# A change to a kernel

A Trainium2 kernel in Tile for eight cores. Each change is traced through the code before it is run; then its result is given, and at the end why.

## The inputs

From the reference program:

~~~python
D_MODEL = 1024
BATCH = 1
SEQ = 1024
DEPTH = 1
CONV_CH = D_MODEL
CONV_K = 31
HEAD_DIM = 128
N_HEADS = D_MODEL // HEAD_DIM
DELTA_W = N_HEADS * HEAD_DIM
SHORT_CONV = 5
N_DIR = 2
CHUNK = 64
D_FF = -(-8 * D_MODEL // (3 * 256)) * 256
PLE_DIM = 256
NORM_EPS = 1e-6
LN_EPS = 1e-5
IN_SIZES = (CONV_CH, CONV_CH, DELTA_W, DELTA_W, DELTA_W, DELTA_W,
            N_DIR * N_HEADS, N_DIR * N_HEADS, D_MODEL, D_MODEL)
IN_TOTAL = sum(IN_SIZES)
kernel_name = "hybrid_conformer_gdn_parallel_block"
_drawn_inputs = setup_float32
def setup_float32(seed: int = 0) -> dict:
    key = jax.random.key(0)
    ks = jax.random.split(key, 32)
    f32 = jnp.float32
    def nrm(k, shape, fan_in):
        return jax.random.normal(k, shape, f32) * (fan_in ** -0.5)
    def gain(k, shape):
        return 1.0 + 0.05 * jax.random.normal(k, shape, f32)
    def small(k, shape):
        return 0.01 * jax.random.normal(k, shape, f32)
    a_log = jnp.log(jax.random.uniform(ks[10], (DEPTH, N_DIR, N_HEADS), f32, 1.0, 16.0))
    dt = jnp.exp(jax.random.uniform(ks[11], (DEPTH, N_DIR, N_HEADS), f32,
                                    float(np.log(1e-3)), float(np.log(1e-1))))
    dt_bias = dt + jnp.log(-jnp.expm1(-dt))
    return {
        "x": jax.random.normal(ks[0], (BATCH, SEQ, D_MODEL), f32),
        "p": jax.random.normal(ks[1], (DEPTH, BATCH, SEQ, PLE_DIM), f32),
        "g_mix": gain(ks[2], (DEPTH, D_MODEL)),
        "w_in": nrm(ks[3], (DEPTH, D_MODEL, IN_TOTAL), D_MODEL),
        "conv_dw_w": nrm(ks[4], (DEPTH, CONV_K, CONV_CH), CONV_K),
        "conv_dw_b": small(ks[5], (DEPTH, CONV_CH)),
        "conv_ln_g": gain(ks[6], (DEPTH, CONV_CH)),
        "conv_ln_b": small(ks[7], (DEPTH, CONV_CH)),
        "w_conv_out": nrm(ks[8], (DEPTH, CONV_CH, D_MODEL), CONV_CH),
        "qkv_conv_w": nrm(ks[9], (DEPTH, SHORT_CONV, 3 * DELTA_W), SHORT_CONV),
        "a_log": a_log,
        "dt_bias": dt_bias,
        "delta_norm_g": gain(ks[12], (DEPTH, HEAD_DIM)),
        "w_delta_out": nrm(ks[13], (DEPTH, DELTA_W, D_MODEL), DELTA_W),
        "w_o": nrm(ks[14], (DEPTH, D_MODEL, D_MODEL), D_MODEL),
        "g_ffn": gain(ks[15], (DEPTH, D_MODEL)),
        "w_gate_up": nrm(ks[16], (DEPTH, D_MODEL, 2 * D_FF), D_MODEL),
        "w_down": nrm(ks[17], (DEPTH, D_FF, D_MODEL), D_FF),
        "g_pl": gain(ks[18], (DEPTH, D_MODEL)),
        "w_pl_gate": nrm(ks[19], (DEPTH, D_MODEL, D_MODEL), D_MODEL),
        "w_pl_proj": nrm(ks[20], (DEPTH, PLE_DIM, D_MODEL), PLE_DIM),
        "g_pl_proj": gain(ks[21], (DEPTH, D_MODEL)),
        "g_final": gain(ks[22], (D_MODEL,)),
    }
def setup_float32(seed=0):
    import zlib
    import numpy as np
    out = dict(_drawn_inputs(seed))
    spreads = {}
    factors = {'conv_dw_b': 8.0,
     'conv_ln_g': 2.96,
     'conv_ln_b': 28.544,
     'delta_norm_g': 4.071,
     'g_pl': 25.42,
     'g_pl_proj': 9.307,
     'g_ffn': 2.696}
    for name, (base, spread) in spreads.items():
        noise = np.random.default_rng([zlib.crc32(name.encode()), seed]).standard_normal(out[name].shape)
        drawn = base * np.exp(spread * noise) if base else spread * noise
        out[name] = __import__('jax').numpy.asarray(drawn.astype(out[name].dtype))
    for name, factor in factors.items():
        out[name] = (out[name] * factor).astype(out[name].dtype)
    return out
def setup_inputs():
    return {k: jnp.asarray(v).astype(jnp.bfloat16) for k, v in setup_float32(0).items()}
~~~

## The kernel

This version passes the check below. Parts that the changes do not touch are left out, as marked.

~~~python
import random
from contextlib import ExitStack
from concourse import mybir, bass
from concourse.libnrt import PhysicalAddress, get_dma_mask_from_physical, logical_to_physical_core_id
from concourse.masks import make_identity
BF = mybir.dt.bfloat16
F32 = mybir.dt.float32
I32 = mybir.dt.int32
A = mybir.AluOpType
ACTF = mybir.ActivationFunctionType
R = ("core_a", "core_b", "hbm")
def input_shard_spec():
    return {
        "conv_dw_w": (None, None, R),
        "conv_dw_b": (None, R),
        "a_log": (None, None, R),
        "dt_bias": (None, None, R),
        "p": (None, None, R, None),
    }
KB = 1024
LIVES = {}
def _life(names, size, a, b):
    for n in names.split():
        LIVES[n] = (size, a, b)
# ... lines 25 to 117 left out
_life("vraw", 2 * KB, 1, 4)
_life("wsa wsb wz hT", 2 * KB, 0, 6)
LIVES["hT"] = (16 * KB, 0, 6)
_life("Xc", 8448, 4, 7)
_life("cpad", 2112, 4, 7)
_life("wsa wsb wz zs", 2 * KB, 0, 7)
_life("zs", 2 * KB, 4, 7)
LIVES["hT"] = (16 * KB, 0, 7)
_life("raw0 raw1 tb", 2 * KB, 1, 6)
_life("tb", 2 * KB, 4, 6)
_life("sendc", 2 * KB, 4, 7)
_life("sendg", 4 * KB, 4, 8)
_life("gotc", 2 * KB, 5, 8)
_life("gotg", 4 * KB, 5, 8)
_life("osq oz dg", 2 * KB, 7, 7)
_life("ident4", KB, 0, 7)
_life("rr", 2 * KB, 7, 7)
del LIVES["rr"], LIVES["send1"], LIVES["got1"]
_life("ptok pT", 512, 10, 10)
_life("wpp", 4 * KB, 10, 10)
_life("gpp", 2 * KB, 10, 10)
_life("gfin", 2 * KB, 10, 12)
_life("plr scr3", 4 * KB, 10, 10)
_life("pl", 4 * KB, 10, 12)
_life("rB", 512, 9, 10)
del LIVES["raw2"], LIVES["raw3"], LIVES["raw4"]
WEND = [8] * 4 + [9] * 2 + [10] * 11 + [11] * 6 + [12] * 2
WSTART = []
BUDGET = 192 * KB
LIMIT = 184 * KB
def _starts():
    use = [sum(v[0] for v in LIVES.values() if v[1] <= p <= v[2]) for p in range(14)]
    lo = 2
    for i in range(25):
        while lo < WEND[i] and any(use[p] + 8 * KB > LIMIT for p in range(lo, WEND[i] + 1)):
            lo += 1
        WSTART.append(lo)
        for p in range(lo, WEND[i] + 1):
            use[p] += 8 * KB
        LIVES[f"w{i}"] = (8 * KB, lo, WEND[i])
_starts()
def _place():
    rnd = random.Random(1)
    for attempt in range(400):
        key = {n: (v[0] * (1 + v[2] - v[1])) * (1.0 if attempt == 0 else rnd.uniform(0.3, 1.7)) for n, v in LIVES.items()}
        done, off, top = [], {}, 0
        for n in sorted(LIVES, key=lambda n: (-key[n], n)):
            sz, a, b = LIVES[n]
            sz = -(-sz // 64) * 64
            busy = sorted((o, o + s) for o, s, a2, b2 in done if not (b2 < a or b < a2))
            o = 0
            for lo, hi in busy:
# ... lines 170 to 178 left out
class ActSets:
    def __init__(self, tc):
        self.tc, self.nc = tc, tc.nc
        self.prev_load = None
        self.cur = []
    def _dep(self, later, earlier):
        self.tc.add_manual_dep(
            later.ins, earlier.ins.name,
            mybir.DependencyInfo(mybir.DependencyClass.NoSync, mybir.DependencyReason.DATA),
            reason="activation table order")
    def switch(self, name):
        ld = self.nc.scalar.preload_act_table_set(name)
        for i in self.cur:
            self._dep(ld, i)
        if self.prev_load is not None and not self.cur:
            self._dep(ld, self.prev_load)
        self.prev_load = ld
        self.cur = []
    def __call__(self, out, in_, func, **kw):
        i = self.nc.scalar.activation(out=out, in_=in_, func=func, **kw)
        if self.prev_load is not None:
            self._dep(i, self.prev_load)
        self.cur.append(i)
        return i
def kernel(tc, ins, outs):
    nc = tc.nc
    G8 = [list(range(8))]
    sp, act, dve, pool_e, pe = nc.sync, nc.scalar, nc.vector, nc.gpsimd, nc.tensor
    pid = nc.sync.partition_id()
    LNEXP, SILU = "natural_log_exp_and_others", "silu_and_others"
    st = ActSets(tc)
# ... lines 210 to 212 left out
    with es:
        const = es.enter_context(tc.sbuf_pool(name="const", bufs=1))
        ps = es.enter_context(tc.psum_pool(name="ps", bufs=6))
        big = es.enter_context(tc.sbuf_pool(name="big", bufs=1))
        offs = _place()
        def T(name, shape, dt, bufs=1):
            if name in offs:
                return big.tile(shape, dt, name=name, tag=name, bufs=bufs, offset=offs[name])
            return const.tile(shape, dt, name=name, tag=name, bufs=bufs)
        def bank(dt=F32, tag="g", shape=None):
            return ps.tile(shape or [128, 512], dt, tag=tag, bufs={"g": 5, "f": 2, "s": 1}[tag], name=tag)
        xs_in = [T(f"x{i}", [128, 1024], BF) for i in range(8)]
        gmixb = T("gmixb", [128, 1024], BF)
        prm_rows = T("prm_rows", [80, 128], BF)
        dtb = T("dtb", [128, 2], BF)
        alb = T("alb", [128, 2], BF)
        def seg(off, name):
            t = T(name, [128, 8, 128], BF)
            sp.dma_start(out=t[:], in_=wi[:, bass.ds(pid * 128 + off, 128)].rearrange("(k p) c -> p k c", p=128))
            return t
# ... lines 233 to 242 left out
        for s in range(3):
            sp.dma_start(out=prm_rows[32 + 5 * s:37 + 5 * s, :], in_=ins["qkv_conv_w"][0][:, bass.ds(pid * 128 + 1024 * s, 128)])
        sp.dma_start(out=prm_rows[31:32, :], in_=ins["conv_dw_b"][:, :])
        sp.dma_start(out=prm_rows[47:48, :], in_=ins["delta_norm_g"][:, :])
        for nm, r0 in (("conv_ln_g", 48), ("conv_ln_b", 56), ("g_ffn", 64), ("g_pl", 72)):
            sp.dma_start(out=prm_rows[r0:r0 + 8, :], in_=ins[nm][0].rearrange("(k c) -> k c", c=128))
        sp.dma_start(out=wab[:], in_=wi[:, 6144:6176].rearrange("(k p) c -> p k c", p=128))
        sp.dma_start(out=dtb[:], in_=ins["dt_bias"][0].rearrange("d o -> (d o)").partition_broadcast(128))
        sp.dma_start(out=alb[:], in_=ins["a_log"][0].rearrange("d o -> (d o)").partition_broadcast(128))
        sp.dma_start(out=tap_rows[0:7, :, :], in_=ins["conv_dw_w"][0][0:28, :].rearrange("(m j) c -> m j c", j=4))
        sp.dma_start(out=tap_rows[7:8, 0:3, :], in_=ins["conv_dw_w"][0][28:31, :].rearrange("(m j) c -> m j c", j=3))
        wv = seg(4096, "wv")
        wz = seg(5120, "wz")
        wgb = seg(1024, "wgb")
        wga = seg(0, "wga")
        wsa = seg(6176, "wsa")
        wsb = seg(7200, "wsb")
        H = [slice(0, 512), slice(512, 1024)]
        W = {}
        def behind(first, later):
            tc.add_manual_dep(later.ins, first.ins.name, mybir.DependencyInfo(mybir.DependencyClass.NoSync, mybir.DependencyReason.DATA), reason="issue order")
        def gate(i, dep):
            if dep is not None:
                tc.add_manual_dep(i.ins, dep.ins.name, mybir.DependencyInfo(mybir.DependencyClass.Sync, mybir.DependencyReason.DATA), reason="load behind an exchange")
        def stage(n, dep=None):
            for i in range(25):
                if WSTART[i] != n:
                    continue
                t = T(f"w{i}", [128, 4096], BF)
                if i < 6 or i >= 23:
                    name = ["w_conv_out", "w_delta_out", "w_o"][i // 2] if i < 6 else "w_pl_gate"
                    hf = i % 2 if i < 6 else i - 23
                    v = t[:].rearrange("p (k n) -> p k n", k=8)
                    gate(sp.dma_start(out=v, in_=ins[name][0][:, hf * 512:(hf + 1) * 512].rearrange("(k p) n -> p k n", p=128)), dep)
                elif i < 17:
                    c = i - 6
                    v = t[:].rearrange("p (k g n) -> p k g n", k=8, g=2)
                    for g in range(2):
                        gate(sp.dma_start(out=v[:, :, g, :], in_=ins["w_gate_up"][0][:, g * 2816 + c * 256: g * 2816 + (c + 1) * 256].rearrange("(k p) n -> p k n", p=128)), dep)
                else:
                    c = i - 17
                    m = 4 if c < 5 else 2
                    v = t[:].rearrange("p (k n) -> p k n", k=4)
                    gate(sp.dma_start(out=v[:, 0:m, :], in_=ins["w_down"][0][c * 512:c * 512 + m * 128, :].rearrange("(k p) n -> p k n", p=128)), dep)
                W[i] = v
        identb = const.tile([128, 128], BF, name="identb")
        make_identity(nc, identb[:])
        identf = const.tile([128, 128], F32, name="identf")
        pool_e.tensor_copy(out=identf[:], in_=identb[:])
        onesb = const.tile([128, 128], BF, name="onesb")
        dve.memset(onesb[:], 1.0)
        onesd = const.tile([128, 128], BF, name="onesd")
        dve.memset(onesd[:], 1.0 / 1024.0)
        onesf = const.tile([128, 128], F32, name="onesf")
        dve.memset(onesf[:], 1.0)
        cst = const.tile([128, 4], F32, name="cst")
        dve.memset(cst[:, 0:1], 1e-6)
        dve.memset(cst[:, 1:2], 1e-5)
        dve.memset(cst[:, 2:3], 1.0)
        dve.memset(cst[:, 3:4], -0.5)
        def rpow(out, in_):
            pool_e.tensor_scalar(out=out, in0=in_, scalar1=1e-6, scalar2=None, op0=A.add)
            pool_e.tensor_tensor(out=out, in0=out, in1=cst[:, 3:4], op=A.pow)
        ms = T("ms", [128, 8], F32)
        rinv = T("rinv", [128, 8], F32)
        hT = T("hT", [128, 8, 1024], BF)
        scr = T("scr", [128, 1024], BF)
        scr2 = T("scr2", [128, 1024], BF)
        st.switch(LNEXP)
        for i2 in range(0, 8, 2):
            for i in (i2, i2 + 1):
                if i % 2 == 0:
                    act.activation(out=scr[:], in_=xs_in[i][:], func=ACTF.Square, scale=1.0 / 32.0, accum_out=ms[:, i:i + 1])
                else:
                    dve.scalar_tensor_tensor(out=scr2[:], in0=xs_in[i][:], scalar=1.0 / 1024.0, in1=xs_in[i][:], op0=A.mult, op1=A.mult, accum_out=ms[:, i:i + 1])
            st(rinv[:, i2:i2 + 2], ms[:, i2:i2 + 2], ACTF.Ln, bias=cst[:, 0:1])
            st(rinv[:, i2:i2 + 2], rinv[:, i2:i2 + 2], ACTF.Exp, scale=-0.5)
            for i in (i2, i2 + 1):
                dve.tensor_scalar(out=xs_in[i][:], in0=xs_in[i][:], scalar1=rinv[:, i:i + 1], scalar2=None, op0=A.mult)
                dve.tensor_tensor(out=xs_in[i][:], in0=xs_in[i][:], in1=gmixb[:], op=A.mult)
                tp = bank(BF, "g", [128, 8, 128])
                for k in range(8):
                    pe.transpose(tp[:, k, :], xs_in[i][:, k * 128:(k + 1) * 128], identb[:])
                act.copy(out=hT[:, :, i * 128:(i + 1) * 128], in_=tp[:])
        pp = bank(BF, "s", [128, 112])
        pe.transpose(pp[:, 0:80], prm_rows[:], identb[0:80, 0:80])
        tap2 = T("tap2", [8, 4, 4, 32], BF)
        pool_e.tensor_copy(out=tap2[:], in_=tap_rows[:].rearrange("p j (c i) -> p c j i", c=4))
        for c in range(4):
            pe.transpose(pp[:, 80 + c * 8:88 + c * 8], tap2[:, c].rearrange("p j i -> p (j i)"), identb[0:8, 0:8])
        prm = const.tile([128, 80], F32, name="prm")
        dve.tensor_copy(out=prm[:], in_=pp[:, 0:80])
# ... lines 335 to 337 left out
        for t in range(15):
            dve.tensor_scalar(out=dsc[:, t, :], in0=identb[:], scalar1=prm[:, 32 + t:33 + t], scalar2=None, op0=A.mult)
        ij = T("ij", [128, 128], I32)
        pool_e.iota(ij[:], pattern=[[-1, 128]], base=0, channel_multiplier=1)
# ... lines 342 to 348 left out
        NEG = -30000.0
# ... lines 350 to 367 left out
        stage(1)
        def proj(w, hf, tag="g"):
            o = bank(tag=tag)
            for k in range(8):
                pe.matmul(o[:], w[:, k, :], hT[:, k, hf * 512:(hf + 1) * 512], start=(k == 0), stop=(k == 7))
            return o
# ... lines 374 to 377 left out
        U = T("U", [128, 4, 8], F32)
# ... lines 379 to 384 left out
        AU = T("AU", [128, 4, 8], F32)
# ... lines 386 to 394 left out
        GG = bank(F32, "s", [128, 4, 8])
# ... lines 396 to 398 left out
        GS = T("GS", [128, 4, 8], F32)
# ... lines 400 to 412 left out
        for hf in range(2):
# ... lines 414 to 427 left out
        for hf in range(2):
            act.copy(out=pads[2][:, 2 + hf * 512:514 + hf * 512], in_=proj(wv, hf, "f")[:])
        for hf in range(2):
# ... lines 431 to 436 left out
        raws = []
# ... lines 438 to 468 left out
        with tc.high_priority(offset=4000):
# ... lines 470 to 477 left out
            XP = T("XPt", [128, 5, 2, 8], F32)
# ... lines 479 to 489 left out
            EX = T("EX", [128, 5, 16], F32)
            st(EX[:].rearrange("p a b -> p (a b)"), XP[:].rearrange("p a b c -> p (a b c)"), ACTF.Exp)
            RC = T("RC", [128, 3, 2, 16], BF)
# ... lines 493 to 498 left out
            RCT = T("RCT", [96, 128], BF)
            rct_copy = dve.tensor_copy(out=RCT[:], in_=rtp[:])
        stage(3)
        with tc.high_priority(offset=4000):
# ... lines 503 to 506 left out
            KQ = T("KQ", [128, 16, 2, 128], BF)
            for g in range(4):
                pool_e.tensor_copy(out=Xg[g][:].rearrange("p a b c -> p (a b) c"), in_=identb[:].unsqueeze(1).broadcast_to([128, 8, 128]))
            for kind in (0, 1):
                for hf in range(2):
# ... lines 512 to 516 left out
                    for d in range(2):
# ... lines 518 to 523 left out
                        E = T("E", [128, 512], BF, bufs=2)
# ... lines 525 to 531 left out
        with tc.high_priority(offset=4000):
            st(vtok[:], vraw[:], ACTF.Silu)
        stage(4)
        with tc.high_priority(offset=4000):
            for l in range(7):
                b = 1 << l
                for g in range(4):
# ... lines 539 to 542 left out
                    P = Pb[g][l % 2]
# ... lines 544 to 553 left out
                for g in range(4):
# ... lines 555 to 558 left out
                    P = Pb[g][l % 2]
# ... lines 560 to 568 left out
                    if l < 6:
                        (dve.tensor_copy if g == 3 else act.copy)(out=x4[:, 0, :, f, :], in_=o4[:, 0])
                    (dve.tensor_copy if g == 1 else act.copy)(out=x4[:, 1, :, s_, :], in_=o4[:, 1])
        with tc.high_priority(offset=4000):
            VK = T("VK", [128, 16, 2, 128], BF)
            DQ = T("DQ", [128, 16, 128], BF)
            for j in range(16):
                c = j % 8
                behind(rct_copy, dve.tensor_scalar(out=VK[:, j, 0, :], in0=vtok[:, c, :], scalar1=EX[:, 4, j:j + 1], scalar2=None, op0=A.mult))
                behind(rct_copy, dve.tensor_scalar(out=VK[:, j, 1, :], in0=ktok[:, c, :], scalar1=EX[:, 0, j:j + 1], scalar2=-1.0, op0=A.mult, op1=A.mult))
                behind(e_exp[3], act.activation(out=KQ[:, j, 0, :], in_=ktok[:, c, :], func=ACTF.Copy, scale=EX[:, 2, j:j + 1]))
                pool_e.tensor_scalar(out=DQ[:, j, :], in0=identb[:], scalar1=EX[:, 1, j:j + 1], scalar2=None, op0=A.mult)
        zs = T("zs", [128, 1024], BF)
        cpad = T("cpad", [128, 1056], BF)
        pool_e.memset(cpad[:, 0:15], 0.0)
        pool_e.memset(cpad[:, 1039:1056], 0.0)
        sendc = T("sendc", [128, 8, 128], BF)
        sendg = T("sendg", [128, 8, 2, 128], BF)
        send2 = T("send2", [128, 8, 128], BF)
        tb = T("tb", [128, 1024], BF)
        st(tb[:], raws[0][:], ACTF.Tanh, scale=0.5)
        dve.scalar_tensor_tensor(out=cpad[:, 15:1039], in0=tb[:], scalar=1.0, in1=raws[1][:], op0=A.add, op1=A.mult)
        Xc = T("Xc", [128, 4, 1056], BF)
        for c in range(4):
            for j in range(4):
                sp.dma_start(out=Xc[32 * j:32 * j + 32, c, 0:1052], in_=cpad[32 * c:32 * c + 32, j:j + 1052])
        for hf in range(2):
            st(zs[:, H[hf]], proj(wz, hf, "f")[:], ACTF.Silu)
        dve.tensor_scalar(out=zs[:], in0=zs[:], scalar1=prm[:, 47:48], scalar2=None, op0=A.mult)
        for hf in range(2):
            o = bank(tag="f")
            for m in range(8):
                for c in range(4):
                    pe.matmul(o[32 * c:32 * c + 32, :], wcv[:, c * 8 + m, :], Xc[:, c, 4 * m + hf * 512:4 * m + hf * 512 + 512], start=(m == 0), stop=(m == 7), tile_position=(0, 32 * c))
            dve.tensor_scalar(out=sendc[:, hf * 4:hf * 4 + 4, :], in0=o[:].rearrange("p (a b) -> p a b", a=4), scalar1=prm[:, 31:32], scalar2=None, op0=A.add)
        stage(5)
        xown = T("xown", [128, 1024], BF)
        sp.dma_start(out=xown[:], in_=x[bass.ds(pid * 128, 128), :])
        gotc = T("gotc", [128, 8, 128], BF)
        with tc.collective(replica_groups=G8, shared_outs=[gotc[:]], sems=1) as cc:
            (r,) = cc.sems
            n = cc.remote_dma_broadcast_einops(gotc[:], sendc[:], remote_sem=r, rearrange="R P S F -> S P R F")
            cc.wait_inc(r, n, acquire=[gotc[:]])
        for g, w in ((0, wsa), (1, wsb)):
            for hf in range(2):
                st(sendg[:, hf * 4:hf * 4 + 4, g, :], proj(w, hf, "f")[:].rearrange("p (a b) -> p a b", a=4), ACTF.Tanh, scale=0.5)
        cv = gotc[:]
        mp = bank(F32, "f", [128, 128])
        for k in range(8):
            pe.matmul(mp[:], onesd[:], gotc[:, k, :], start=(k == 0), stop=(k == 7))
        xc = T("xc", [128, 8, 128], BF)
        dve.tensor_tensor(out=xc[:], in0=cv, in1=mp[:].unsqueeze(1).broadcast_to([128, 8, 128]), op=A.subtract)
        xsq = T("xsq", [128, 8, 128], BF)
        dve.tensor_tensor(out=xsq[:], in0=xc[:], in1=xc[:], op=A.mult)
        vp = bank(F32, "f", [128, 1])
        for k in range(8):
            pe.matmul(vp[:], xsq[:, k, :], onesd[:, 0:1], start=(k == 0), stop=(k == 7))
        vcol = T("vcol", [128, 2], F32)
        rsd = T("rsd", [128, 128], F32)
        dve.tensor_scalar(out=vcol[:, 0:1], in0=vp[:], scalar1=1e-5, scalar2=None, op0=A.add)
        pool_e.tensor_tensor(out=vcol[:, 1:2], in0=vcol[:, 0:1], in1=cst[:, 3:4], op=A.pow)
        dve.tensor_scalar(out=rsd[:], in0=identf[:], scalar1=vcol[:, 1:2], scalar2=None, op0=A.mult)
        rp = bank(F32, "f", [128, 128])
        pe.matmul(rp[:], onesf[:], rsd[:], start=True, stop=True)
        dve.tensor_tensor(out=xc[:], in0=xc[:], in1=rp[:].unsqueeze(1).broadcast_to([128, 8, 128]), op=A.mult)
        cn = T("cn", [128, 8, 128], BF)
        for k in range(8):
            st(cn[:, k, :], xc[:, k, :], ACTF.Silu, scale=prm[:, 48 + k:49 + k], bias=prm[:, 56 + k:57 + k])
        t1 = T("t1", [128, 8, 128], F32)
        yT = T("yT", [128, 8, 128], BF)
        first_mm = {}
        def chmajor(w, src, hf, tag="g"):
            o = bank(tag=tag)
            for n4 in range(4):
                for k in range(8):
                    mm = pe.matmul(o[:, n4 * 128:(n4 + 1) * 128], W[w[hf]][:, k, n4 * 128:(n4 + 1) * 128], src[:, k, :], start=(n4 == 0 and k == 0), stop=(k == 7), skip_group_check=True)
                    first_mm.setdefault(w[hf], mm)
            return o[:].rearrange("p (a b) -> p a b", a=4)
        for hf in range(2):
            act.copy(out=t1[:, hf * 4:hf * 4 + 4, :], in_=chmajor((0, 1), cn, hf, "f"))
        stage(6)
        with tc.high_priority(offset=4000):
            UW = T("UW", [128, 16, 2, 128], BF)
            AQ = T("AQ", [128, 16, 2, 128], BF)
            order = []
            for i in range(4):
                order += [(0, 2 * i), (1, 6 - 2 * i)]
            def make_aq(n, d, c):
                j = d * 8 + c
                o2 = bank()
                o2v = o2[:].rearrange("p (e a b) -> p e a b", e=2, a=2)
                for e in range(2):
                    pe.matmul(o2v[:, e, 1], qtok[:, c + e, :], DQ[:, j + e, :], start=(e == 0), stop=False, skip_group_check=True)
                for e in range(2):
                    pe.matmul(o2v[:, e], UW[:, j + e, 1, :], KQ[:, j + e], start=False, stop=True, skip_group_check=True)
                (dve.tensor_copy if n % 2 else act.copy)(out=AQ[:, j:j + 2], in_=o2v)
            for n, (d, c) in enumerate(order):
                j = d * 8 + c
                g, m = d * 2 + c // 4, c % 4
                o = bank()
                for e in range(2):
                    pe.matmul(o[:, e * 256:(e + 1) * 256], Xg[g][:, 1, m + e, :], VK[:, j + e].rearrange("p a b -> p (a b)"), start=(e == 0), stop=True, skip_group_check=True)
                ov = o[:].rearrange("p (e a b) -> p e a b", e=2, a=2)
                (act.copy if n % 2 else dve.tensor_copy)(out=UW[:, j:j + 2], in_=ov)
                if n >= 2:
                    make_aq(n - 2, *order[n - 2])
            for n in (6, 7):
                make_aq(n, *order[n])
        stage(7)
        with tc.high_priority(offset=4000):
            S = [T(f"S{d}", [128, 8, 128], BF) for d in range(2)]
            for step in range(7):
                for d in range(2):
                    c = step if d == 0 else 7 - step
                    cn = c + 1 if d == 0 else c - 1
                    j = d * 8 + c
                    o = bank(F32, "g", [128, 128])
                    pe.matmul(o[:], KQ[:, j, 0, :], UW[:, j, 0, :], start=True, stop=(step == 0))
                    if step:
                        pe.matmul(o[:], AQ[:, j, 0, :], S[d][:, c, :], start=False, stop=True)
                    if step:
                        dve.scalar_tensor_tensor(out=S[d][:, cn, :], in0=S[d][:, c, :], scalar=EX[:, 3, j:j + 1], in1=o[:], op0=A.mult, op1=A.add)
                    else:
                        act.copy(out=S[d][:, cn, :], in_=o[:])
        with tc.high_priority(offset=4000):
            for hf in range(2):
                o = bank()
                for c4 in range(4):
                    c = hf * 4 + c4
                    first = c4 == 0
                    oc = o[:, c4 * 128:(c4 + 1) * 128]
                    for d in range(2):
                        j = d * 8 + c
                        pe.matmul(oc, UW[:, j, 0, :], KQ[:, j, 1, :], start=first, stop=False, skip_group_check=True)
                        first = False
                        if not (c == 0 and d == 0) and not (c == 7 and d == 1):
                            pe.matmul(oc, S[d][:, c, :], AQ[:, j, 1, :], start=False, stop=True, skip_group_check=True)
                osq = T("osq", [128, 512], BF, bufs=2)
                act.activation(out=osq[:], in_=o[:], func=ACTF.Square)
                sso = bank(F32, "g", [128, 4])
                for c4 in range(4):
                    pe.matmul(sso[:, c4:c4 + 1], osq[:, c4 * 128:(c4 + 1) * 128], onesb[:, 0:1], start=(c4 == 0), stop=True, skip_group_check=True)
                orr = T("orr", [128, 2, 4], F32, bufs=2)
                dve.tensor_scalar(out=orr[:, 0, :], in0=sso[:], scalar1=1.0 / 128.0, scalar2=1e-6, op0=A.mult, op1=A.add)
                pool_e.tensor_tensor(out=orr[:, 1, :], in0=orr[:, 0, :], in1=cst[:, 3:4].broadcast_to([128, 4]), op=A.pow)
                oz = T("oz", [128, 512], F32)
                dve.tensor_tensor(out=oz[:], in0=o[:], in1=zs[:, hf * 512:(hf + 1) * 512], op=A.mult)
                dg = T("dg", [128, 4, 128], BF, bufs=2)
                dve.tensor_tensor(out=dg[:], in0=ident4[:], in1=orr[:, 1, :].unsqueeze(2).broadcast_to([128, 4, 128]), op=A.mult)
                rbo = bank()
                pe.matmul(rbo[:], onesb[:], dg[:].rearrange("p a b -> p (a b)"), start=True, stop=True)
                dve.tensor_tensor(out=send2[:, hf * 4:hf * 4 + 4, :], in0=oz[:].rearrange("p (a b) -> p a b", a=4), in1=rbo[:].rearrange("p (a b) -> p a b", a=4), op=A.mult)
        gotg = T("gotg", [128, 8, 2, 128], BF)
        with tc.collective(replica_groups=G8, shared_outs=[gotg[:]], sems=1) as cc:
            (r,) = cc.sems
            n = cc.remote_dma_broadcast_einops(gotg[:].rearrange("p r a b -> p r (a b)"), sendg[:].rearrange("p r a b -> p r (a b)"), remote_sem=r, rearrange="R P S F -> S P R F")
            cc.wait_inc(r, n, acquire=[gotg[:]])
        dve.scalar_tensor_tensor(out=t1[:], in0=gotg[:, :, 0, :], scalar=1.0, in1=t1[:], op0=A.add, op1=A.mult)
        got2 = T("got2", [128, 8, 128], BF)
        with tc.collective(replica_groups=G8, shared_outs=[got2[:]], sems=1) as cc:
            (r,) = cc.sems
            n = cc.remote_dma_broadcast_einops(got2[:], send2[:], remote_sem=r, rearrange="R P S F -> S P R F")
            cc.wait_inc(r, n, acquire=[got2[:]])
        for hf in range(2):
            o = chmajor((2, 3), got2, hf)
            if hf == 0:
                gate_mm = first_mm[2]
                stage(8, gate_mm)
            t2 = T("t2", [128, 4, 128], F32, bufs=2)
            dve.scalar_tensor_tensor(out=t2[:], in0=gotg[:, hf * 4:hf * 4 + 4, 1, :], scalar=1.0, in1=o, op0=A.add, op1=A.mult)
            dve.tensor_tensor(out=yT[:, hf * 4:hf * 4 + 4, :], in0=t1[:, hf * 4:hf * 4 + 4, :], in1=t2[:], op=A.add)
        stage(9)
        xr2 = T("xr2", [128, 1024], F32)
        nst = T("nst", [128, 3, 4], F32)
        def half_T(hf, gcol, dst, i):
            hb = T("hb", [128, 512], BF, bufs=2)
            act.copy(out=hb[:], in_=xr2[:, H[hf]])
            sq = T("sqs", [128, 512], F32, bufs=2)
            act.activation(out=sq[:], in_=xr2[:, H[hf]], func=ACTF.Square, scale=1.0 / 32.0, accum_out=nst[:, i, hf:hf + 1])
            tp = bank(BF, "g", [128, 4, 128])
            for k in range(4):
                pe.transpose(tp[:, k, :], hb[:, k * 128:(k + 1) * 128], identb[:])
            dve.tensor_tensor(out=dst[:, hf * 4:hf * 4 + 4, :], in0=tp[:], in1=prm[:, gcol + hf * 4:gcol + hf * 4 + 4].unsqueeze(2).broadcast_to([128, 4, 128]), op=A.mult)
        def rstd(i):
            pool_e.tensor_scalar(out=nst[:, i, 2:3], in0=nst[:, i, 0:1], scalar1=nst[:, i, 1:2], scalar2=1e-6, op0=A.add, op1=A.add)
            pool_e.tensor_tensor(out=nst[:, i, 3:4], in0=nst[:, i, 2:3], in1=cst[:, 3:4], op=A.pow)
            return nst[:, i, 3:4]
        h2 = T("h2", [128, 8, 128], BF)
        for hf in range(2):
            o = bank()
            for k in range(8):
                pe.matmul(o[:], yT[:, k, :], W[4 + hf][:, k, :], start=(k == 0), stop=(k == 7))
            dve.scalar_tensor_tensor(out=xr2[:, H[hf]], in0=o[:], scalar=0.5, in1=xown[:, H[hf]], op0=A.mult, op1=A.add)
            half_T(hf, 64, h2, 0)
        r0 = rstd(0)
        rdg = T("rdg", [128, 128], F32)
        dve.tensor_scalar(out=rdg[:], in0=identf[:], scalar1=r0, scalar2=None, op0=A.mult)
        rB = T("rB", [128, 128], F32)
        rb = bank(F32, "s", [128, 128])
        pe.matmul(rb[:], onesf[:], rdg[:], start=True, stop=True)
        act.copy(out=rB[:], in_=rb[:])
        stage(10)
        ptok = T("ptok", [128, 256], BF)
        sp.dma_start(out=ptok[:], in_=ins["p"][0][0])
        wpp = T("wpp", [128, 2, 1024], BF)
        sp.dma_start(out=wpp[:], in_=ins["w_pl_proj"][0].rearrange("(k p) n -> p k n", p=128))
        gpp = T("gpp", [128, 1024], BF)
        sp.dma_start(out=gpp[:], in_=ins["g_pl_proj"][0].partition_broadcast(128))
        gfin = T("gfin", [128, 1024], BF)
        sp.dma_start(out=gfin[:], in_=ins["g_final"][:].partition_broadcast(128))
        hh = T("hh", [128, 22, 128], BF)
        for c in range(11):
            o = bank()
            ov = o[:].rearrange("p (g a b) -> p g a b", g=2, a=2)
            first = True
            for g in range(2):
# ... lines 785 to 787 left out
                        first = False
            gu = T("gu", [128, 2, 2, 128], F32, bufs=3)
            dve.tensor_tensor(out=gu[:].rearrange("p g a b -> p (g a) b"), in0=o[:].rearrange("p (x b) -> p x b", b=128), in1=rB[:].unsqueeze(1).broadcast_to([128, 4, 128]), op=A.mult)
            sg = T("sg", [128, 2, 128], F32, bufs=3)
            st(sg[:], gu[:, 0], ACTF.Silu)
            dve.tensor_tensor(out=hh[:, 2 * c:2 * c + 2, :], in0=gu[:, 1], in1=sg[:], op=A.mult)
        tp = bank(BF, "f", [128, 2, 128])
        for k in range(2):
            pe.transpose(tp[:, k, :], ptok[:, k * 128:(k + 1) * 128], identb[:])
        pT = T("pT", [128, 2, 128], BF)
        act.copy(out=pT[:], in_=tp[:])
        plr = T("plr", [128, 1024], F32)
        pss = T("pss", [128, 2], F32)
        scr3 = T("scr3", [128, 1024], F32)
        for hf in range(2):
            o = bank(tag="f")
            for k in range(2):
                pe.matmul(o[:], pT[:, k, :], wpp[:, k, hf * 512:(hf + 1) * 512], start=(k == 0), stop=(k == 1))
            act.copy(out=plr[:, hf * 512:(hf + 1) * 512], in_=o[:])
        act.activation(out=scr3[:], in_=plr[:], func=ACTF.Square, scale=1.0 / 32.0, accum_out=pss[:, 0:1])
        rpow(pss[:, 1:2], pss[:, 0:1])
        pl = T("pl", [128, 1024], F32)
        dve.tensor_scalar(out=pss[:, 1:2], in0=pss[:, 1:2], scalar1=0.5, scalar2=None, op0=A.mult)
        dve.scalar_tensor_tensor(out=pl[:], in0=plr[:], scalar=pss[:, 1:2], in1=gpp[:], op0=A.mult, op1=A.mult)
        stage(11)
        h3 = T("h3", [128, 8, 128], BF)
        for hf in range(2):
            o = bank()
            for f in range(22):
                pe.matmul(o[:], hh[:, f, :], W[17 + f // 4][:, f % 4, H[hf]], start=(f == 0), stop=(f == 21))
            dve.tensor_tensor(out=xr2[:, H[hf]], in0=o[:], in1=xr2[:, H[hf]], op=A.add)
            half_T(hf, 72, h3, 1)
            dve.tensor_tensor(out=xr2[:, H[hf]], in0=xr2[:, H[hf]], in1=pl[:, H[hf]], op=A.add)
# ... lines 821 to 825 left out
        for hf in range(2):
# ... lines 827 to 841 left out
        NP = 4
# ... lines 843 to 862 left out
~~~

## The check

Each version is built for the chip and then run in the instruction-level simulator with its race detector on. The run must end, and the outputs must be finite and agree with the reference within bounds. A version can fail by a data race, a semaphore race, a deadlock, NaN or inf, wrong values, a read of memory that it has not written, or a refusal by the build. The simulator fills memory that was never written with NaN and refuses most reads of bytes that still belong to an earlier tile. Tile gives a tile its slot at its first write; tiles of one tag take their slots in the order in which the code first writes them, while other ready work may be reordered; a deadlock over slots is found when the kernel is built. The race detector takes semaphore waits and drains, with what follows from them, as order. Queue order serves between TensorE's matmuls and transposes, except in the row-tile case below; on another engine it does not order a compute instruction's write after an earlier compute instruction's read, whatever the distance. It also counts as data races, when nothing orders them, two engines on one PSUM bank and 32-partition quadrant, reads included; two matmuls from different row tiles of one tiling mode into one bank and quadrant; and two Pool instructions in which different Q7 cores both read or both write the same 16 partitions, the cores being counted from each operand's start partition. A wait on an engine's compute instruction covers its earlier compute instructions. Most reads of SBUF or PSUM bytes last written under another tensor's name are refused, padding included.

## Change 1, to the kernel above

~~~diff
--- before.py
+++ after.py
@@ -140,6 +140,15 @@
 _life("plr scr3", 4 * KB, 10, 10)
 _life("pl", 4 * KB, 10, 12)
 _life("rB", 512, 9, 10)
+_life("VK", 8 * KB, 4, 7)
+del LIVES["UW"], LIVES["tb"]
+_life("AQ", 8 * KB, 6, 7)
+_life("gotg", 4 * KB, 8, 8)
+_life("sendg", 4 * KB, 5, 8)
+_life("xc xsq cn", 2 * KB, 6, 8)
+_life("t1", 4 * KB, 8, 8)
+_life("yT xown", 2 * KB, 8, 9)
+_life("rsd", 512, 6, 8)
 del LIVES["raw2"], LIVES["raw3"], LIVES["raw4"]
 WEND = [8] * 4 + [9] * 2 + [10] * 11 + [11] * 6 + [12] * 2
 WSTART = []
@@ -264,7 +273,17 @@
         def gate(i, dep):
             if dep is not None:
                 tc.add_manual_dep(i.ins, dep.ins.name, mybir.DependencyInfo(mybir.DependencyClass.Sync, mybir.DependencyReason.DATA), reason="load behind an exchange")
+        gates = {}
+        prev_w = []
+        def wload(out, in_, dep):
+            i = sp.dma_start(out=out, in_=in_)
+            if dep is not None:
+                gate(i, dep)
+            if prev_w:
+                behind(prev_w[-1], i)
+            prev_w.append(i)
         def stage(n, dep=None):
+            dep = gates.get("late") if n > 8 else dep
             for i in range(25):
                 if WSTART[i] != n:
                     continue
@@ -273,17 +292,17 @@
                     name = ["w_conv_out", "w_delta_out", "w_o"][i // 2] if i < 6 else "w_pl_gate"
                     hf = i % 2 if i < 6 else i - 23
                     v = t[:].rearrange("p (k n) -> p k n", k=8)
-                    gate(sp.dma_start(out=v, in_=ins[name][0][:, hf * 512:(hf + 1) * 512].rearrange("(k p) n -> p k n", p=128)), dep)
+                    wload(v, ins[name][0][:, hf * 512:(hf + 1) * 512].rearrange("(k p) n -> p k n", p=128), dep)
                 elif i < 17:
                     c = i - 6
                     v = t[:].rearrange("p (k g n) -> p k g n", k=8, g=2)
                     for g in range(2):
-                        gate(sp.dma_start(out=v[:, :, g, :], in_=ins["w_gate_up"][0][:, g * 2816 + c * 256: g * 2816 + (c + 1) * 256].rearrange("(k p) n -> p k n", p=128)), dep)
+                        wload(v[:, :, g, :], ins["w_gate_up"][0][:, g * 2816 + c * 256: g * 2816 + (c + 1) * 256].rearrange("(k p) n -> p k n", p=128), dep)
                 else:
                     c = i - 17
                     m = 4 if c < 5 else 2
                     v = t[:].rearrange("p (k n) -> p k n", k=4)
-                    gate(sp.dma_start(out=v[:, 0:m, :], in_=ins["w_down"][0][c * 512:c * 512 + m * 128, :].rearrange("(k p) n -> p k n", p=128)), dep)
+                    wload(v[:, 0:m, :], ins["w_down"][0][c * 512:c * 512 + m * 128, :].rearrange("(k p) n -> p k n", p=128), dep)
                 W[i] = v
         identb = const.tile([128, 128], BF, name="identb")
         make_identity(nc, identb[:])
@@ -309,21 +328,26 @@
         scr = T("scr", [128, 1024], BF)
         scr2 = T("scr2", [128, 1024], BF)
         st.switch(LNEXP)
-        for i2 in range(0, 8, 2):
-            for i in (i2, i2 + 1):
-                if i % 2 == 0:
-                    act.activation(out=scr[:], in_=xs_in[i][:], func=ACTF.Square, scale=1.0 / 32.0, accum_out=ms[:, i:i + 1])
-                else:
-                    dve.scalar_tensor_tensor(out=scr2[:], in0=xs_in[i][:], scalar=1.0 / 1024.0, in1=xs_in[i][:], op0=A.mult, op1=A.mult, accum_out=ms[:, i:i + 1])
-            st(rinv[:, i2:i2 + 2], ms[:, i2:i2 + 2], ACTF.Ln, bias=cst[:, 0:1])
-            st(rinv[:, i2:i2 + 2], rinv[:, i2:i2 + 2], ACTF.Exp, scale=-0.5)
-            for i in (i2, i2 + 1):
-                dve.tensor_scalar(out=xs_in[i][:], in0=xs_in[i][:], scalar1=rinv[:, i:i + 1], scalar2=None, op0=A.mult)
-                dve.tensor_tensor(out=xs_in[i][:], in0=xs_in[i][:], in1=gmixb[:], op=A.mult)
-                tp = bank(BF, "g", [128, 8, 128])
-                for k in range(8):
-                    pe.transpose(tp[:, k, :], xs_in[i][:, k * 128:(k + 1) * 128], identb[:])
-                act.copy(out=hT[:, :, i * 128:(i + 1) * 128], in_=tp[:])
+        def x_square(i):
+            if i % 2 == 0:
+                act.activation(out=scr[:], in_=xs_in[i][:], func=ACTF.Square, scale=1.0 / 32.0, accum_out=ms[:, i:i + 1])
+            else:
+                dve.scalar_tensor_tensor(out=scr2[:], in0=xs_in[i][:], scalar=1.0 / 1024.0, in1=xs_in[i][:], op0=A.mult, op1=A.mult, accum_out=ms[:, i:i + 1])
+        with tc.high_priority(offset=4000):
+            for i in range(4):
+                x_square(i)
+            for i2 in range(0, 8, 2):
+                st(rinv[:, i2:i2 + 2], ms[:, i2:i2 + 2], ACTF.Ln, bias=cst[:, 0:1])
+                st(rinv[:, i2:i2 + 2], rinv[:, i2:i2 + 2], ACTF.Exp, scale=-0.5)
+                for i in (i2, i2 + 1):
+                    dve.tensor_scalar(out=xs_in[i][:], in0=xs_in[i][:], scalar1=rinv[:, i:i + 1], scalar2=None, op0=A.mult)
+                    dve.tensor_tensor(out=xs_in[i][:], in0=xs_in[i][:], in1=gmixb[:], op=A.mult)
+                    if i + 4 < 8:
+                        x_square(i + 4)
+                    tp = bank(BF, "g", [128, 8, 128])
+                    for k in range(8):
+                        pe.transpose(tp[:, k, :], xs_in[i][:, k * 128:(k + 1) * 128], identb[:])
+                    act.copy(out=hT[:, :, i * 128:(i + 1) * 128], in_=tp[:])
         pp = bank(BF, "s", [128, 112])
         pe.transpose(pp[:, 0:80], prm_rows[:], identb[0:80, 0:80])
         tap2 = T("tap2", [8, 4, 4, 32], BF)
@@ -583,9 +607,8 @@
         pool_e.memset(cpad[:, 0:15], 0.0)
         pool_e.memset(cpad[:, 1039:1056], 0.0)
         sendc = T("sendc", [128, 8, 128], BF)
-        sendg = T("sendg", [128, 8, 2, 128], BF)
         send2 = T("send2", [128, 8, 128], BF)
-        tb = T("tb", [128, 1024], BF)
+        tb = raws[0]
         st(tb[:], raws[0][:], ACTF.Tanh, scale=0.5)
         dve.scalar_tensor_tensor(out=cpad[:, 15:1039], in0=tb[:], scalar=1.0, in1=raws[1][:], op0=A.add, op1=A.mult)
         Xc = T("Xc", [128, 4, 1056], BF)
@@ -602,25 +625,20 @@
                     pe.matmul(o[32 * c:32 * c + 32, :], wcv[:, c * 8 + m, :], Xc[:, c, 4 * m + hf * 512:4 * m + hf * 512 + 512], start=(m == 0), stop=(m == 7), tile_position=(0, 32 * c))
             dve.tensor_scalar(out=sendc[:, hf * 4:hf * 4 + 4, :], in0=o[:].rearrange("p (a b) -> p a b", a=4), scalar1=prm[:, 31:32], scalar2=None, op0=A.add)
         stage(5)
-        xown = T("xown", [128, 1024], BF)
-        sp.dma_start(out=xown[:], in_=x[bass.ds(pid * 128, 128), :])
         gotc = T("gotc", [128, 8, 128], BF)
         with tc.collective(replica_groups=G8, shared_outs=[gotc[:]], sems=1) as cc:
             (r,) = cc.sems
             n = cc.remote_dma_broadcast_einops(gotc[:], sendc[:], remote_sem=r, rearrange="R P S F -> S P R F")
             cc.wait_inc(r, n, acquire=[gotc[:]])
-        for g, w in ((0, wsa), (1, wsb)):
-            for hf in range(2):
-                st(sendg[:, hf * 4:hf * 4 + 4, g, :], proj(w, hf, "f")[:].rearrange("p (a b) -> p a b", a=4), ACTF.Tanh, scale=0.5)
         cv = gotc[:]
-        mp = bank(F32, "f", [128, 128])
+        mp = bank(F32, "s", [128, 128])
         for k in range(8):
             pe.matmul(mp[:], onesd[:], gotc[:, k, :], start=(k == 0), stop=(k == 7))
         xc = T("xc", [128, 8, 128], BF)
         dve.tensor_tensor(out=xc[:], in0=cv, in1=mp[:].unsqueeze(1).broadcast_to([128, 8, 128]), op=A.subtract)
         xsq = T("xsq", [128, 8, 128], BF)
         dve.tensor_tensor(out=xsq[:], in0=xc[:], in1=xc[:], op=A.mult)
-        vp = bank(F32, "f", [128, 1])
+        vp = bank(F32, "s", [128, 1])
         for k in range(8):
             pe.matmul(vp[:], xsq[:, k, :], onesd[:, 0:1], start=(k == 0), stop=(k == 7))
         vcol = T("vcol", [128, 2], F32)
@@ -628,14 +646,16 @@
         dve.tensor_scalar(out=vcol[:, 0:1], in0=vp[:], scalar1=1e-5, scalar2=None, op0=A.add)
         pool_e.tensor_tensor(out=vcol[:, 1:2], in0=vcol[:, 0:1], in1=cst[:, 3:4], op=A.pow)
         dve.tensor_scalar(out=rsd[:], in0=identf[:], scalar1=vcol[:, 1:2], scalar2=None, op0=A.mult)
-        rp = bank(F32, "f", [128, 128])
+        rp = bank(F32, "s", [128, 128])
         pe.matmul(rp[:], onesf[:], rsd[:], start=True, stop=True)
         dve.tensor_tensor(out=xc[:], in0=xc[:], in1=rp[:].unsqueeze(1).broadcast_to([128, 8, 128]), op=A.mult)
+        sendg = T("sendg", [128, 8, 2, 128], BF)
+        for g, w in ((0, wsa), (1, wsb)):
+            for hf in range(2):
+                st(sendg[:, hf * 4:hf * 4 + 4, g, :], proj(w, hf, "f")[:].rearrange("p (a b) -> p a b", a=4), ACTF.Tanh, scale=0.5)
         cn = T("cn", [128, 8, 128], BF)
         for k in range(8):
             st(cn[:, k, :], xc[:, k, :], ACTF.Silu, scale=prm[:, 48 + k:49 + k], bias=prm[:, 56 + k:57 + k])
-        t1 = T("t1", [128, 8, 128], F32)
-        yT = T("yT", [128, 8, 128], BF)
         first_mm = {}
         def chmajor(w, src, hf, tag="g"):
             o = bank(tag=tag)
@@ -644,11 +664,9 @@
                     mm = pe.matmul(o[:, n4 * 128:(n4 + 1) * 128], W[w[hf]][:, k, n4 * 128:(n4 + 1) * 128], src[:, k, :], start=(n4 == 0 and k == 0), stop=(k == 7), skip_group_check=True)
                     first_mm.setdefault(w[hf], mm)
             return o[:].rearrange("p (a b) -> p a b", a=4)
-        for hf in range(2):
-            act.copy(out=t1[:, hf * 4:hf * 4 + 4, :], in_=chmajor((0, 1), cn, hf, "f"))
         stage(6)
         with tc.high_priority(offset=4000):
-            UW = T("UW", [128, 16, 2, 128], BF)
+            UW = VK
             AQ = T("AQ", [128, 16, 2, 128], BF)
             order = []
             for i in range(4):
@@ -680,16 +698,16 @@
             for step in range(7):
                 for d in range(2):
                     c = step if d == 0 else 7 - step
-                    cn = c + 1 if d == 0 else c - 1
+                    nx = c + 1 if d == 0 else c - 1
                     j = d * 8 + c
                     o = bank(F32, "g", [128, 128])
                     pe.matmul(o[:], KQ[:, j, 0, :], UW[:, j, 0, :], start=True, stop=(step == 0))
                     if step:
                         pe.matmul(o[:], AQ[:, j, 0, :], S[d][:, c, :], start=False, stop=True)
                     if step:
-                        dve.scalar_tensor_tensor(out=S[d][:, cn, :], in0=S[d][:, c, :], scalar=EX[:, 3, j:j + 1], in1=o[:], op0=A.mult, op1=A.add)
+                        dve.scalar_tensor_tensor(out=S[d][:, nx, :], in0=S[d][:, c, :], scalar=EX[:, 3, j:j + 1], in1=o[:], op0=A.mult, op1=A.add)
                     else:
-                        act.copy(out=S[d][:, cn, :], in_=o[:])
+                        act.copy(out=S[d][:, nx, :], in_=o[:])
         with tc.high_priority(offset=4000):
             for hf in range(2):
                 o = bank()
@@ -718,12 +736,17 @@
                 rbo = bank()
                 pe.matmul(rbo[:], onesb[:], dg[:].rearrange("p a b -> p (a b)"), start=True, stop=True)
                 dve.tensor_tensor(out=send2[:, hf * 4:hf * 4 + 4, :], in0=oz[:].rearrange("p (a b) -> p a b", a=4), in1=rbo[:].rearrange("p (a b) -> p a b", a=4), op=A.mult)
+        t1 = T("t1", [128, 8, 128], F32)
+        for hf in range(2):
+            act.copy(out=t1[:, hf * 4:hf * 4 + 4, :], in_=chmajor((0, 1), cn, hf, "f"))
         gotg = T("gotg", [128, 8, 2, 128], BF)
         with tc.collective(replica_groups=G8, shared_outs=[gotg[:]], sems=1) as cc:
             (r,) = cc.sems
             n = cc.remote_dma_broadcast_einops(gotg[:].rearrange("p r a b -> p r (a b)"), sendg[:].rearrange("p r a b -> p r (a b)"), remote_sem=r, rearrange="R P S F -> S P R F")
             cc.wait_inc(r, n, acquire=[gotg[:]])
         dve.scalar_tensor_tensor(out=t1[:], in0=gotg[:, :, 0, :], scalar=1.0, in1=t1[:], op0=A.add, op1=A.mult)
+        yT = T("yT", [128, 8, 128], BF)
+        xown = T("xown", [128, 1024], BF)
         got2 = T("got2", [128, 8, 128], BF)
         with tc.collective(replica_groups=G8, shared_outs=[got2[:]], sems=1) as cc:
             (r,) = cc.sems
@@ -732,7 +755,8 @@
         for hf in range(2):
             o = chmajor((2, 3), got2, hf)
             if hf == 0:
-                gate_mm = first_mm[2]
+                gate_mm = gates["late"] = first_mm[2]
+                wload(xown[:], x[bass.ds(pid * 128, 128), :], gate_mm)
                 stage(8, gate_mm)
             t2 = T("t2", [128, 4, 128], F32, bufs=2)
             dve.scalar_tensor_tensor(out=t2[:], in0=gotg[:, hf * 4:hf * 4 + 4, 1, :], scalar=1.0, in1=o, op0=A.add, op1=A.mult)
@@ -768,14 +792,6 @@
         pe.matmul(rb[:], onesf[:], rdg[:], start=True, stop=True)
         act.copy(out=rB[:], in_=rb[:])
         stage(10)
-        ptok = T("ptok", [128, 256], BF)
-        sp.dma_start(out=ptok[:], in_=ins["p"][0][0])
-        wpp = T("wpp", [128, 2, 1024], BF)
-        sp.dma_start(out=wpp[:], in_=ins["w_pl_proj"][0].rearrange("(k p) n -> p k n", p=128))
-        gpp = T("gpp", [128, 1024], BF)
-        sp.dma_start(out=gpp[:], in_=ins["g_pl_proj"][0].partition_broadcast(128))
-        gfin = T("gfin", [128, 1024], BF)
-        sp.dma_start(out=gfin[:], in_=ins["g_final"][:].partition_broadcast(128))
         hh = T("hh", [128, 22, 128], BF)
         for c in range(11):
             o = bank()
@@ -791,6 +807,14 @@
             sg = T("sg", [128, 2, 128], F32, bufs=3)
             st(sg[:], gu[:, 0], ACTF.Silu)
             dve.tensor_tensor(out=hh[:, 2 * c:2 * c + 2, :], in0=gu[:, 1], in1=sg[:], op=A.mult)
+        ptok = T("ptok", [128, 256], BF)
+        wload(ptok[:], ins["p"][0][0], gate_mm)
+        wpp = T("wpp", [128, 2, 1024], BF)
+        wload(wpp[:], ins["w_pl_proj"][0].rearrange("(k p) n -> p k n", p=128), gate_mm)
+        gpp = T("gpp", [128, 1024], BF)
+        wload(gpp[:], ins["g_pl_proj"][0].partition_broadcast(128), gate_mm)
+        gfin = T("gfin", [128, 1024], BF)
+        wload(gfin[:], ins["g_final"][:].partition_broadcast(128), gate_mm)
         tp = bank(BF, "f", [128, 2, 128])
         for k in range(2):
             pe.transpose(tp[:, k, :], ptok[:, k * 128:(k + 1) * 128], identb[:])
~~~

### Trace

1. The hunks, in order:
- Lives: VK 4-7, AQ 6-7, gotg 8-8, sendg 5-8, xc/xsq/cn 6-8, t1 8-8, yT/xown 8-9, rsd 6-8. UW and tb are deleted.
- `wload`: each weight load gets a NoSync edge behind the previous one. `stage` takes `gates["late"]` for n > 8.
- x loop: squares are issued four rows ahead, in a high-priority block.
- `tb = raws[0]`, so the tanh runs in place. `sendg` is allocated later.
- The xown load moves to phase 8. mp, vp and rp go from tag "f" to tag "s" (one buffer).
- The sendg projections move after rp. t1 and its chmajor((0, 1)) move to the end of phase 7.
- `UW = VK`. The integer `cn` becomes `nx`.
- xown, ptok, wpp, gpp and gfin load through `wload` with a gate.

2. x loop. `ms` columns 0-3 are written first. Trip i2=0 reads columns 0:2, then i=0 and i=1 write columns 4 and 5. Trip i2=2 reads 2:4 and writes 6 and 7. Trip i2=4 reads 4:6, written two trips before; i2=6 reads 6:8 and `i + 4 < 8` is false. Is any row squared after it was scaled? Row 4 is squared at i=0 and scaled at i=4; row 7 is squared at i=3 and scaled at i=7. All squares see raw x. scr and scr2 are only written.

3. Table order. Ln and Exp go through `st`, which ties them to the preload. Square does not, as earlier. The priority block leaves `st.switch(LNEXP)` outside, yet the Ln edge to `prev_load` remains. The Trainium skill's page "ScalarE: Activation LUTs" describes cheap functions as present in every set, and square is in the 1-ULP class; the back end also puts a load before each activation that needs one.

4. `tb = raws[0]`. `st(tb[:], raws[0][:], ACTF.Tanh, scale=0.5)` reads and writes the same elements in one instruction. The next line reads `tb[:]` and `raws[1][:]`. Does a later line want the old raws[0]? No printed line does; the lines filling raws are left out. Its life, 1-6 by the earlier `_life("raw0 raw1 tb", ..., 1, 6)`, covers phase 4.

5. `UW = VK`, both [128, 16, 2, 128] BF. The pairs j run 0, 14, 2, 12, 4, 10, 6, 8. At n=0 the matmuls read VK[:, 0] and VK[:, 1] into o, then the copy writes VK[:, 0:2]. It needs o, so both matmuls have completed. At n=2 `make_aq(0, 0, 0)` reads UW[:, 0] and UW[:, 1], already replaced. Does a later n read a pair already overwritten as VK? n=3 takes j=12 and n=7 takes j=8; each pair occurs once. Phase 7 reads UW[:, j, 0] for all 16 j: covered. VK's life 4-7 reaches the last read, in the output loop before t1.

6. The name `cn`. chmajor((0, 1), cn, ...) now runs after the state loop, which formerly bound `cn` to an integer. The loop now writes `nx = c + 1 if d == 0 else c - 1` and all its uses (two S writes) say `nx`. Phases 6 and 7 bind c, d, j, g, m, n, o, none of which is `cn` or `w` inside chmajor. The tile survives.

7. Tag "s", one bank. mp is read by the subtract; vp's matmul reads xsq, made from xc after that subtract, so mp is finished. vp is read into vcol; rp's matmul needs rsd, which needs vcol. rp is read by the multiply into xc. The next "s" tile printed is rb in phase 9. Each new tile depends on the reader of the last, so no cycle forms. Banks remain 5 + 2 + 1 = 8.

8. Tag "f". Order: conv outputs, four sendg projections, two chmajor outputs, then phase 10. Each has an ACT or DVE reader directly after it. The chmajor ones wait on cn, whose inputs come from gotc and not from a later "f" tile.

9. Lives against program order. xc, xsq, rsd and cn are first written after stage(5) but their life begins at 6. They may therefore lie on a tile whose life ends at 5. Is such a tile still used after xc in phase 5? The printed reads there are gotc (5-8), hT, wsa, wsb (to 7), prm, identf, onesd, onesf and cst (const); none ends at 5. Phase-6 starters such as AQ intersect 6-8 and stay apart from them.

10. t1 and gotg have life 8-8 but are allocated in phase 7, so they may lie on AQ, VK, zs, oz, hT or sendc. The last AQ, VK and zs reads are in the second high-priority block, above `t1 = T(...)`. hT's last printed reader is the sendg projection in phase 5; the sendc broadcast is in phase 5 too. In the code every old reader stands before the new writer, and no old reader depends on t1 or gotg. t1 is read last before stage(9), and gotg too. xown and yT, 8-9, are written from the start of phase 8 and read before stage(10).

11. Could remote data land in gotg while the local core still uses those bytes? `shared_outs=[gotg[:]]` gives the collective the tile, and the code order above puts the old users first; `wait_inc(..., acquire=[gotg[:]])` guards the readers. sendg is written in full (two g, two hf of four rows) before its broadcast.

12. Weight loads. `behind(prev_w[-1], i)` points from the previous load to the new one, both on SP, in code order. The chain near the gate is stage(7), xown, stage(8), stage(9), stage(10), ptok, wpp, gpp, gfin, stage(11). Can a load needed by the gate matmul stand behind a gated one? The gate is the first matmul on W[2] and got2. got2 needs send2, and chmajor((0, 1)) needs W[0] and W[1], used already before stage(6) in the old version. W[2] must start by 7 or the dictionary lookup fails. WSTART depends on lives left out; the printed edits remove UW (8 KiB) and tb, shorten gotg, t1, xown and xc at the front, and extend VK through 7 at most in exchange for UW. Pressure falls, so nothing printed pushes W[2] later.

13. Space. The whole list of lives and the rest of _place are left out, so neither the sum nor the packing under `BUDGET` can be formed. `_starts` fills weights against LIMIT 184 KiB, leaving 8 KiB for fragmentation. A search over 400 attempts may still fail; this remains open. UW and tb are no longer allocated, so neither falls into const.

14. Moved small loads. ptok is written before its transpose, wpp before its matmul, and gpp before `pl`. All are SBUF writes by SP. `gate_mm` is bound at hf == 0. xown is filled in full, [128, 1024], before the phase 9 add.

15. Weighing. No certain fault was found. The riskiest access is the write to UW over VK, closed by the copy's need for o and by each j pair occurring once; next is the reuse of phase-7 bytes by gotg and t1, closed by code order. What remains is the unseen packing and starts. The forecast is that the version passes.

Verdict before the run: it passes the check (chance of passing: 82 in 100).

### Result

The version passed the check.

## Why change 1 passed

A near version deadlocked:

~~~text
concourse.bass_interp.DeadlockException: Deadlock detected!
Tile g_1837 (needed by I-1838, InstMatmult from kernel.py::708) is waiting for a slot of tag 'g' (without tag= or offset=, a tile's tag is its name) of pool 'ps' (bufs=5); all of that tag's slots are held by g_1802, g_1809, g_1817, g_1825, g_1833.
Tile S1_1798 (needed by I-1804, InstTensorCopy from kernel.py::714) is waiting for a slot of tag 'S1' (without tag= or offset=, a tile's tag is its name) of pool 'big' (bufs=1); live tiles on the bytes of that tag's free slots: t1_1642.
[cut]
~~~

From that version to this one (the hunks that bear on the fault; one other is left out):

~~~diff
--- before.py
+++ after.py
@@ -144,5 +144,6 @@
 del LIVES["UW"], LIVES["tb"]
 _life("AQ", 8 * KB, 6, 7)
-_life("sendg gotg", 4 * KB, 8, 8)
+_life("gotg", 4 * KB, 8, 8)
+_life("sendg", 4 * KB, 5, 8)
 _life("xc xsq cn", 2 * KB, 6, 8)
 _life("t1", 4 * KB, 8, 8)
@@ -656,7 +657,4 @@
         for k in range(8):
             st(cn[:, k, :], xc[:, k, :], ACTF.Silu, scale=prm[:, 48 + k:49 + k], bias=prm[:, 56 + k:57 + k])
-        t1 = T("t1", [128, 8, 128], F32)
-        yT = T("yT", [128, 8, 128], BF)
-        xown = T("xown", [128, 1024], BF)
         first_mm = {}
         def chmajor(w, src, hf, tag="g"):
@@ -667,6 +665,4 @@
                     first_mm.setdefault(w[hf], mm)
             return o[:].rearrange("p (a b) -> p a b", a=4)
-        for hf in range(2):
-            act.copy(out=t1[:, hf * 4:hf * 4 + 4, :], in_=chmajor((0, 1), cn, hf, "f"))
         stage(6)
         with tc.high_priority(offset=4000):
@@ -703,5 +699,5 @@
                 for d in range(2):
                     c = step if d == 0 else 7 - step
-                    cn = c + 1 if d == 0 else c - 1
+                    nx = c + 1 if d == 0 else c - 1
                     j = d * 8 + c
                     o = bank(F32, "g", [128, 128])
@@ -710,7 +706,7 @@
                         pe.matmul(o[:], AQ[:, j, 0, :], S[d][:, c, :], start=False, stop=True)
                     if step:
-                        dve.scalar_tensor_tensor(out=S[d][:, cn, :], in0=S[d][:, c, :], scalar=EX[:, 3, j:j + 1], in1=o[:], op0=A.mult, op1=A.add)
+                        dve.scalar_tensor_tensor(out=S[d][:, nx, :], in0=S[d][:, c, :], scalar=EX[:, 3, j:j + 1], in1=o[:], op0=A.mult, op1=A.add)
                     else:
-                        act.copy(out=S[d][:, cn, :], in_=o[:])
+                        act.copy(out=S[d][:, nx, :], in_=o[:])
         with tc.high_priority(offset=4000):
             for hf in range(2):
@@ -741,4 +737,7 @@
                 pe.matmul(rbo[:], onesb[:], dg[:].rearrange("p a b -> p (a b)"), start=True, stop=True)
                 dve.tensor_tensor(out=send2[:, hf * 4:hf * 4 + 4, :], in0=oz[:].rearrange("p (a b) -> p a b", a=4), in1=rbo[:].rearrange("p (a b) -> p a b", a=4), op=A.mult)
+        t1 = T("t1", [128, 8, 128], F32)
+        for hf in range(2):
+            act.copy(out=t1[:, hf * 4:hf * 4 + 4, :], in_=chmajor((0, 1), cn, hf, "f"))
         gotg = T("gotg", [128, 8, 2, 128], BF)
         with tc.collective(replica_groups=G8, shared_outs=[gotg[:]], sems=1) as cc:
~~~

The easiest break was `t1`. It has life 8 to 8, so its bytes may be shared with tiles that end at 7, and a slot is taken at the first write. The near version wrote it before `stage(6)`, with `act.copy(out=t1[...], in_=chmajor((0, 1), cn, hf, "f"))`. Its message says S1 waits on bytes where `t1_1642` is live.

`t1` is released only after the `yT` adds. These read `t2`, which needs `got2`, then `send2`, and `send2` needs S1: a cycle. The tag "g" wait, with all five slots held, is likely the state loop's matmuls queued behind S1.

The passing version writes `t1` after the last `send2` write. The old readers of shared bytes precede it and none needs `t1`, so S1 can be released first. The rule is Tile's, that a slot is taken at the first write, together with the message.

The later chmajor call also needs `cn` to remain the tile, which `nx = c + 1 if d == 0 else c - 1` secures. `sendg` gets life 5 to 8, matching its writes after `stage(5)`. With 8 to 8 it could likely have met the same trap; the printed message does not name it. Moving the `yT` and `xown` calls changes no slot time by itself, since a slot is taken at the first write and not at the call. Tile found the near version's cycle while building, so no program existed.

The trace in hindsight. The forecast was right. Step 10 decided it: old readers stand before the new writer, "and no old reader depends on t1 or gotg". That is the condition the near version broke. Step 6 closed the name clash that the move creates. Step 15 ranked the UW write over VK as riskiest, while the near run shows the `t1` placement was the sharper edge.

Steps 12 and 13 rested on left-out lives and on partly hidden `_place`, and step 4 on the left-out raws lines. Step 11 leaned on `shared_outs` without a printed rule for remote arrival. The pass settles the packing, the weight starts and the slot order for this build, and shows no race reported in the simulator. Behaviour on a chip is not run.

To carry over. When a hand-placed tile's life is shortened at the front, check that its first write comes after the last readers of the tiles ending before that life, and that none of those readers or writers depends on the tile's own release.
